# A change to a kernel

A Trainium2 kernel in Tile. Each change is traced through the code before it is run; then its result is given, and at the end why.

## The inputs

From the reference program:

~~~python
D_MODEL = 2048
BATCH = 1
SEQ = 512
DEPTH = 1
CHUNK = 64
PLE_DIM = 256
EPS = 1e-6
A_HEADS = 8
A_HEAD_DIM = 128
A_WIDTH = A_HEADS * A_HEAD_DIM
IDX_HEADS = 16
IDX_DIM = 64
TOPK_MAX = 256
R_HEADS = 8
R_KEY_DIM = 128
R_VAL_DIM = 128
R_WIDTH = R_HEADS * R_VAL_DIM
ROPE_BASE = 10000.0
N_BUCKETS = 32
MAX_DISTANCE = 128
SPLITS = (A_WIDTH, A_WIDTH, A_WIDTH, A_WIDTH,
          IDX_HEADS * IDX_DIM, IDX_DIM, IDX_HEADS,
          R_HEADS * R_KEY_DIM, R_HEADS * R_KEY_DIM,
          R_WIDTH, R_WIDTH,
          D_MODEL, D_MODEL)
IN_WIDTH = int(sum(SPLITS))
SPLIT_POINTS = tuple(int(s) for s in np.cumsum(SPLITS)[:-1])
kernel_name = 'hybrid_dsa_retention_gated_block'
_drawn_inputs = setup_inputs
def setup_inputs(seed: int = 0) -> dict:
    key = jax.random.key(seed)
    ks = jax.random.split(key, 14)
    f32 = jnp.float32
    x = jax.random.normal(ks[0], (BATCH, SEQ, D_MODEL), f32)
    p = jax.random.normal(ks[1], (DEPTH, BATCH, SEQ, PLE_DIM), f32)
    offsets = jax.random.randint(ks[2], (BATCH, 1), 0, 64) * CHUNK
    positions = (offsets + jnp.arange(SEQ)[None, :]).astype(jnp.int32)
    w_in = jax.random.normal(ks[3], (DEPTH, D_MODEL, IN_WIDTH), f32) * D_MODEL ** -0.5
    norm_gain = 1.0 + 0.02 * jax.random.normal(ks[4], (DEPTH, D_MODEL), f32)
    w_a_out = jax.random.normal(ks[5], (DEPTH, A_WIDTH, D_MODEL), f32) * A_WIDTH ** -0.5
    w_b_out = jax.random.normal(ks[6], (DEPTH, R_WIDTH, D_MODEL), f32) * R_WIDTH ** -0.5
    w_o = jax.random.normal(ks[7], (DEPTH, D_MODEL, D_MODEL), f32) * D_MODEL ** -0.5
    ret_gn_gain = 1.0 + 0.02 * jax.random.normal(ks[8], (DEPTH, R_WIDTH), f32)
    w_ple = jax.random.normal(ks[9], (DEPTH, PLE_DIM, D_MODEL), f32) * PLE_DIM ** -0.5
    w_ple_gate = jax.random.normal(ks[10], (DEPTH, D_MODEL, D_MODEL), f32) * D_MODEL ** -0.5
    rel_bias = 0.5 * jax.random.normal(ks[11], (N_BUCKETS, A_HEADS), f32)
    final_gain = 1.0 + 0.02 * jax.random.normal(ks[12], (D_MODEL,), f32)
    return {'x': x, 'p': p, 'positions': positions, 'w_in': w_in, 'norm_gain': norm_gain,
            'w_a_out': w_a_out, 'w_b_out': w_b_out, 'w_o': w_o, 'ret_gn_gain': ret_gn_gain,
            'w_ple': w_ple, 'w_ple_gate': w_ple_gate, 'rel_bias': rel_bias,
            'final_gain': final_gain}
def setup_inputs(seed=0):
    import zlib
    import numpy as np
    out = dict(_drawn_inputs(seed))
    spreads = {}
    factors = {'norm_gain': 4.383, 'ret_gn_gain': 8.0, 'rel_bias': 3.247, 'final_gain': 2.908}
    for name, (base, spread) in spreads.items():
        noise = np.random.default_rng([zlib.crc32(name.encode()), seed]).standard_normal(out[name].shape)
        drawn = base * np.exp(spread * noise) if base else spread * noise
        out[name] = __import__('jax').numpy.asarray(drawn.astype(out[name].dtype))
    for name, factor in factors.items():
        out[name] = (out[name] * factor).astype(out[name].dtype)
    return out
~~~

## The kernel

This version passes the check below. Parts that the changes do not touch are left out, as marked.

~~~python
import collections
import contextlib
import heapq
import math
import concourse.bass as bass
import concourse.tile as tile
from concourse import mybir
F32 = mybir.dt.float32
F32R = mybir.dt.float32r
BF = mybir.dt.bfloat16
I32 = mybir.dt.int32
AF = mybir.ActivationFunctionType
OP = mybir.AluOpType
L = 512
D = 2048
KT = D // 128
NH = 8
NT = L // 128
EPS = 1e-6
NEG = -1e30
TOFF = [0, 128, 384, 768]
JOFF = [0, 512, 1024]
IOFF = [0, 0, 256, 640]
TWO_PI_INV = 1.0 / (2.0 * math.pi)
ROUND = 12582912.0
PI_A, PI_B = 6.25, 0.03125
PI_C = 0.00193500518798828125
PI_D = 2.0 * math.pi - PI_A - PI_B - PI_C
PI_CLAMP = 3.1415925
def block_kernel(tc, xT, pT, posb, posq, w_in, w_v, w_ik, w_a, w_b, w_o, w_ple, w_gate,
                 w_gt, w_pt, fgb, tab, gains, cst, dec, out, out_a, out_b):
    nc = tc.nc
    pe, dve, act, pool, sp = nc.tensor, nc.vector, nc.scalar, nc.gpsimd, nc.sync
    with contextlib.ExitStack() as ctx:
        cp = ctx.enter_context(tc.tile_pool(name="consts", bufs=1))
        up = ctx.enter_context(tc.tile_pool(name="slots", bufs=U_BUFS))
        bp = ctx.enter_context(tc.tile_pool(name="big", bufs=BIG_BUFS))
        wp = ctx.enter_context(tc.tile_pool(name="weights", bufs=W_BUFS))
        sm = ctx.enter_context(tc.tile_pool(name="small", bufs=8))
        pp = ctx.enter_context(tc.tile_pool(name="psum", bufs=8, space=bass.MemoryType.PSUM))
        dp = ctx.enter_context(tc.tile_pool(name="dram", bufs=1, space=bass.MemoryType.DRAM))
        if MANUAL:
            ctx.enter_context(tc.manual_schedule())
        def U(name, dt=F32):
            return up.tile([128, L], dt, name=name, tag="u")
        def B(name, dt=F32):
            return bp.tile([128, 1280], dt, name=name, tag="b")
        def P(name):
            return pp.tile([128, L], F32, name=name, tag="p")
        def S(name, n):
            return sm.tile([128, n], F32, name=name, tag=f"s{n}")
        def tok(t):
            return slice(128 * t, 128 * t + 128)
        units = []
        loaded = {}
        state = {"raw": 0, "split": 0}
        pool_units = []
        def block(src, chunks, cols=128):
            ids, k0 = [], 0
            for nk in chunks:
                ids.append(len(units))
                units.append((src, k0, nk, cols))
                k0 += nk
            return ids
        def view(t, nk, cols):
            return t.rearrange("p a c -> p (a c)")[:, 0:nk * cols].rearrange("p (a c) -> p a c", c=cols)
        def load_to(n):
            while state["raw"] < min(n, len(units)):
                i = state["raw"]
                src, k0, nk, cols = units[i]
                if nk * cols <= L and i < 4:
                    t = U("wraw4").rearrange("p (a c) -> p a c", c=128)
                else:
                    t = wp.tile([128, 8, 128], F32, name="wraw", tag="wraw", bufs=RAW_BUFS)
                sp.dma_start(view(t, nk, cols), src[:, k0:k0 + nk, :])
                loaded[i] = t
                state["raw"] += 1
        def split_to(n):
            while state["split"] < min(n, len(units)):
                i = state["split"]
                load_to(i + 1)
                _, _, nk, cols = units[i]
                raw = view(loaded[i], nk, cols)
                if nk * cols == L:
                    h, l = (U(n, F32R).rearrange("p (a c) -> p a c", c=cols) for n in ("wh4", "wl4"))
                else:
                    h, l = (view(wp.tile([128, 8, 128], F32R, name=n, tag=n), nk, cols) for n in ("wh", "wl"))
                act.activation(h, raw, AF.Copy)
                e = pool if nk * cols == 1024 and any(a <= i < b for a, b in pool_units) else dve
                later(1 if e is dve else 2, lambda e=e, l=l, raw=raw, h=h: e.tensor_sub(l, raw, h.bitcast(F32)))
                loaded[i] = (h, l)
                state["split"] += 1
        todo = collections.deque()
        bg = collections.deque()
        soon = []
        tick = [0, 0]
        def later(n, f):
            if n <= 0:
                return f()
            tick[1] += 1
            heapq.heappush(soon, (tick[0] + n, tick[1], f))
        def step():
            tick[0] += 1
            while soon and soon[0][0] <= tick[0]:
                heapq.heappop(soon)[2]()
            if todo:
                f = todo.popleft()
                if f is not None:
                    f()
            elif bg and tick[0] % BG_RATE == 0:
                bg.popleft()()
        def drain():
            while todo or soon:
                step()
        def ksteps(ids):
            return [(i, k) for i in ids for k in range(units[i][2])]
        def gemms(jobs, ahead=None):
            pss = [P(j[4]) for j in jobs]
            seqs = [ksteps(j[0]) for j in jobs]
            n = len(seqs[0])
            for s in range(n):
                for ps, seq, (_, w, parts, c, _) in zip(pss, seqs, jobs):
                    i, k = seq[s]
                    if k == 0:
                        split_to(i + (ahead or AHEAD))
                        load_to(i + AHEAD + LOADS)
                    h, l = loaded[i]
                    a, b = parts[s][0][:, c], parts[s][1][:, c]
                    o = ps[:w.stop - w.start, c]
                    pe.matmul(o, h[:, k, w], a, start=(s == 0), stop=False)
                    pe.matmul(o, h[:, k, w], b, start=False, stop=False)
                    pe.matmul(o, l[:, k, w], a, start=False, stop=(s == n - 1))
                    step()
            return pss
        ALL = slice(0, L)
        def gemm(ids, parts, name, c=ALL):
            return gemms([(ids, slice(0, 128), parts, c, name)])[0]
        K8 = (8, 8)
        col = lambda g, m: w_in[g + m]
        AQ, AK, AZ, IQ, RQ, RK, RZ, GA, GB = 0, 8, 16, 24, 32, 40, 48, 56, 72
        u_ik = block(w_ik, (2, 2, 4, 4, 4), 208)
        u_iq = [None] + [block(col(IQ, m), K8) for m in range(1, 8)]
        u_r, u_rv = [], []
        for h in range(NH):
            if h % 4 == 0:
                u_rv.append(block(w_v[h // 4], (2,) * 8, 512))
            u_r.append([block(col(g, h), K8) for g in (RQ, RK)])
        u_rz = [block(col(RZ, h), K8) for h in range(NH)]
        u_c1 = [(block(col(GB, m), K8), block(w_b[m], (8,))) for m in range(16)]
        u_a, u_av = [], []
        for h in range(NH):
            if h % 4 == 0:
                u_av.append(block(w_v[2 + h // 4], (2,) * 8, 512))
            u_a.append([block(col(g, h), K8) for g in (AQ, AK)])
        u_az = [block(col(AZ, h), K8) for h in range(NH)]
        u_c2 = [(block(col(GA, m), K8), block(w_a[m], (8,))) for m in range(16)]
        u_d = [block(w_o[m], K8) for m in range(16)]
        pool_units.extend((u[0][0][0] + 4, u[-1][1][-1] + 11) for u in (u_r, u_a))
        u_e = [(block(w_gate[m], K8), block(w_ple[m], (2,))) for m in range(MF)]
        u_t = block(w_gt[0], (2,) * 4 + (1,) * 8, 512), block(w_pt[0], (1, 1), 512)
        g_sb = cp.tile([128, 40], F32, name="g_sb")
        sp.dma_start(g_sb, gains)
        ng, fg, gn = g_sb[:, 0:16], g_sb[:, 16:32], g_sb[:, 32:40]
        xs = []
        for k in range(KT):
            if k in (1, 2, 4, 8, 12):
                load_to(state["raw"] + 1)
            if k < 10:
                t = U("xk")
                sp.dma_start(t, xT[:, k, :])
                xs.append(t)
            elif k % 2 == 0:
                t = B("xk2")
                sp.dma_start(t[:, 0:1024].rearrange("p (a c) -> p a c", a=2), xT[:, k:k + 2, :])
                xs += [t[:, 0:512], t[:, 512:1024]]
        cs = cp.tile([128, 130], F32, name="cs")
        ident, invf, halfpi = cs[:, 0:128], cs[:, 128:129], cs[:, 129:130]
        pos_i = U("pos_i", I32)
        posq_i = cp.tile([128, 128], I32, name="posq_i")
        tb = cp.tile([128, 65], F32, name="tb")
        ones = cp.tile([128, 128], F32, name="ones")
        dve.memset(ones, 1.0)
        mhalf = cp.tile([128, 16], F32, name="mhalf")
        dve.memset(mhalf, -0.5)
        hparts = []
        acc = [None, None]
        def rms_acc(src, k, c=ALL):
            sq = U("sq")
            act.activation(sq[:, c], src, AF.Square)
            i = k % 2
            if acc[i] is None:
                acc[i] = sq
            else:
                (pool, dve)[i].tensor_add(acc[i][:, c], acc[i][:, c], sq[:, c])
        warm = cp.tile([128, L], BF, name="warm")
        dve.memset(warm, 0.0)
        wact = cp.tile([128, 16], F32, name="wact")
        act.activation(wact, mhalf, AF.Copy)
        ps_w = P("ps_warm")
        for i in range(WARM):
            pe.matmul(ps_w, warm[:, 0:128], warm, start=(i == 0), stop=(i == WARM - 1))
        def x_split(k):
            h = U("hh", F32R)
            l = U("hl", F32R)
            act.activation(h, xs[k], AF.Copy, scale=ng[:, k:k + 1])
            dve.scalar_tensor_tensor(l, xs[k], ng[:, k:k + 1], h.bitcast(F32), op0=OP.mult, op1=OP.subtract)
            hparts.append((h, l))
        def rstd_nat(name, ts=range(NT)):
            ps = P("ps_ms")
            for t in ts:
                pe.matmul(ps[:, t:t + 1], acc[0][:, tok(t)], ones[:, 0:1], start=True, stop=True)
            r = cp.tile([128, NT], F32, name=name)
            c = slice(ts[0], ts[-1] + 1)
            dve.tensor_scalar(r[:, c], ps[:, c], 1.0 / D, EPS, op0=OP.mult, op1=OP.add)
            pool.tensor_tensor(r[:, c], r[:, c], mhalf[:, c], op=OP.pow)
            return r
        def bcast(r, name, ts=range(NT)):
            ps = P("ps_bc")
            for t in ts:
                pe.matmul(ps[:, tok(t)], r[:, t:t + 1].to_broadcast([128, 128]), ident, start=True, stop=True)
            o = U(name)
            c = slice(128 * ts[0], 128 * ts[-1] + 128)
            act.activation(o[:, c], ps[:, c], AF.Copy)
            return o, ps
        x_split(0)
        split_to(1)
        step()
        x_split(1)
        split_to(2)
        step()
        sp.dma_start(cs, cst)
        sp.dma_start(pos_i, posb)
        sp.dma_start(posq_i, posq)
        sp.dma_start(tb, tab)
        for k in range(2, KT):
            todo.append(lambda k=k: x_split(k))
            if k in (4, 5):
                todo.append(None)
            if k == 11:
                todo.extend([None] * 5)
        for k in range(KT):
            todo.extend([lambda k=k: rms_acc(xs[k], k), None])
        ps_ikw, ps_iq0 = gemms([(u_ik, slice(0, 80), hparts, ALL, "ps_ikw"),
                                (u_ik, slice(80, 208), hparts, slice(128, L), "ps_iq")], 2)
        def iq_split(ps):
            ta = U("ta", F32R)
            tz = U("tz", F32R)
            act.activation(ta[0:64, 128:], ps[0:64, 128:], AF.Copy)
            act.activation(tz[64:128, 128:], ps[64:128, 128:], AF.Copy)
            dve.tensor_sub(ta[64:128, 128:], ps[0:64, 128:], ta[0:64, 128:].bitcast(F32))
            dve.tensor_sub(tz[0:64, 128:], ps[64:128, 128:], tz[64:128, 128:].bitcast(F32))
            return ta, tz
        R = {}
        kraw = U("kraw")
        act.activation(kraw[:80, :], ps_ikw[:80, :], AF.Copy)
        ix = iq_split(ps_iq0)
        def f_sum():
            dve.tensor_add(acc[0], acc[0], acc[1])
        def f_rnat():
            R["nat"] = rstd_nat("r_nat")
            acc[0] = acc[1] = None
            r2w = cp.tile([128, NT], F32, name="r2w")
            dve.tensor_mul(r2w, R["nat"], R["nat"])
            dve.tensor_scalar(r2w, r2w, 2.0 ** -5, None, op0=OP.mult)
            R["r2w"] = r2w
        wq = cp.tile([128, NT, 16], F32, name="wq")
# ... lines 267 to 284 left out
        def f_keys2():
            kn, kmv, krs = R["k"]
            kd = U("kd")
            for t in range(NT):
                c = slice(128 * t, 128 * t + 64)
                for s in range(2):
                    dve.tensor_scalar(kd[:, 128 * t + 64 * s:128 * t + 64 * s + 64], kn[:, c],
                                      kmv[:, 2 * t:2 * t + 1], krs[:, t:t + 1], op0=OP.subtract, op1=OP.mult)
            R["kd"] = kd
        def f_keys3():
            ps = P("ps_kT")
            for t in range(NT):
                pe.transpose(ps[:, tok(t)], R["kd"][:, tok(t)], ident)
            ikh = U("ikh", F32R)
            ikl = U("ikl", F32R)
            act.activation(ikh, ps, AF.Copy)
            dve.tensor_sub(ikl, ps, ikh.bitcast(F32))
            R["ik"] = ikh, ikl
        relf = U("relf")
        thr = cp.tile([128, 128], F32, name="thr")
        d3 = cp.tile([128, 3, 32], BF, name="d3")
        def f_bcast():
            R["b"] = bcast(R["nat"], "r_b")[0]
        def f_pos():
# ... lines 309 to 314 left out
            dl = cp.tile([128, 32], F32, name="dl")
# ... lines 316 to 320 left out
        def f_rope1():
            ang = U("ang")
            dve.tensor_copy(ang, pos_i)
            dve.tensor_scalar(ang, ang, invf, None, op0=OP.mult)
            kk = U("kk")
            dve.tensor_scalar(kk, ang, TWO_PI_INV, ROUND, op0=OP.mult, op1=OP.add)
            dve.tensor_scalar(kk, kk, ROUND, None, op0=OP.subtract)
            R["ang"], R["kk"] = ang, kk
        def f_turns(i):
            ang = R["ang"]
            for c in (PI_A, PI_B, PI_C, PI_D)[2 * i:2 * i + 2]:
                dve.scalar_tensor_tensor(ang, R["kk"], -c, ang, op0=OP.mult, op1=OP.add)
            if i:
                dve.tensor_scalar(ang, ang, PI_CLAMP, -PI_CLAMP, op0=OP.min, op1=OP.max)
        def f_rope2():
            ang = R["ang"]
            st = U("st")
            act.activation(st, ang, AF.Sin)
            dve.scalar_tensor_tensor(ang, ang, -1.0, ang, op0=OP.mult, op1=OP.max)
            ct = U("ct")
            act.activation(ct, ang, AF.Sin, scale=-1.0, bias=halfpi)
            R["ct"], R["st"] = ct, st
        def f_rope3():
            ct, st, r_b = R["ct"], R["st"], R["b"]
            dve.tensor_mul(ct, ct, r_b)
            dve.tensor_mul(st[0:64, :], st[0:64, :], r_b[0:64, :])
            dve.scalar_tensor_tensor(st[64:128, :], st[64:128, :], -1.0, r_b[64:128, :], op0=OP.mult, op1=OP.mult)
# ... lines 348 to 371 left out
        def index_tile(m, ix):
            todo.extend(N3)
            for s in range(2):
                for t in range(1, NT):
                    todo.append(lambda s=s, t=t: index_score(2 * m + s, ix[s], t))
# ... lines 377 to 380 left out
        mneg = cp.tile([128, 1280], BF, name="mneg")
        def f_masks():
            for t in range(1, NT):
                o = IOFF[t] + 128 * t + 64
                dve.memset(R["isc"][0:64, o:o + 64], -3.2e38)
            dve.memset(mneg[:, 0:128], 0.0)
            dve.memset(mneg[0:64, 64:128], NEG)
        todo.append(f_masks)
        def topk_round(t, last):
            a = R["isc"][:, IOFF[t]:IOFF[t] + 128 * (t + 1)]
            m8 = S("m8", 8)
            dve.max(m8, a)
            dve.match_replace(out=a, in_to_replace=m8, in_values=a, imm_value=-3.39e38)
            if last:
                dve.tensor_scalar(mneg[:, TOFF[t]:TOFF[t] + 128 * (t + 1)], a, -3.3e38, NEG,
                                  op0=OP.is_gt, op1=OP.mult)
        scr = dp.tile([NH, 128, 1280], F32, name="scr")
        bias_e = {}
        def bias_mask(g, j):
            ln = 128 * (g // 8 + 1)
            if j == 0:
                bias_e[g] = []
            mk = U("mk", BF)
            q = 4 * g + j
            dve.tensor_scalar(mk[:, :ln], relf[:, :ln], thr[:, q:q + 1], None, op0=OP.is_ge)
            bias_e[g].append(mk)
# ... lines 407 to 426 left out
        for r in range(16):
            for t in range(1, NT):
                bg.append(lambda r=r, t=t: topk_round(t, r == 15))
        def split(src, name, lag=0):
            h = U(name + "h", F32R)
            l = U(name + "l", F32R)
            later(lag, lambda: act.activation(h, src, AF.Copy))
            later(lag and lag + 1, lambda: dve.tensor_sub(l, src, h.bitcast(F32)))
            return h, l
        def three(o, lhs, rhs, cl, cr):
            pe.matmul(o, lhs[0][:, cl], rhs[0][:, cr], start=True, stop=False)
            pe.matmul(o, lhs[0][:, cl], rhs[1][:, cr], start=False, stop=False)
            pe.matmul(o, lhs[1][:, cl], rhs[0][:, cr], start=False, stop=True)
        def values(ids, name):
            pss = [P("ps_vn") for _ in range(NT)]
            seq = ksteps(ids)
# ... lines 443 to 456 left out
            return vs
        def flip(dst, src, n, pairs):
            d = dst[:, 0:128 * n].rearrange("p (t q) -> p t q", q=128)
            f = src[:, 0:128 * n].rearrange("p (t q) -> p t q", q=128)
            for i in pairs:
                a, b = divmod(i, 4)
                dve.transpose(out=d[32 * a:32 * a + 32, :, 32 * b:32 * b + 32],
                              in_=f[32 * b:32 * b + 32, :, 32 * a:32 * a + 32])
        yTs = []
        def rotate(ps):
            a = U("ra")
            b = U("rb")
            ct, st = R["ct"], R["st"]
            dve.tensor_mul(a, ps, ct)
            dve.tensor_mul(b[0:64, :], ps[64:128, :], st[64:128, :])
            dve.tensor_mul(b[64:128, :], ps[0:64, :], st[0:64, :])
            dve.tensor_add(a, a, b)
            return a
        def retention_head(h, vs):
# ... lines 476 to 485 left out
            E = {}
            def scores():
                ps = P("ps_rs")
                for t in range(NT):
                    pe.matmul(ps[:, tok(t)], sk[:, tok(t)], sq[:, tok(t)], start=True, stop=True)
                at = U("at")
                dve.tensor_mul(at.rearrange("p (t q) -> p t q", t=NT), ps.rearrange("p (t q) -> p t q", t=NT),
                               dect[:, None, 0:128].to_broadcast([128, NT, 128]))
                E["at"] = at
            def keys(i):
                if i == 0:
                    E["kn"] = U("kn")
                if i < 4:
                    flip(E["kn"], sk, 3, range(4 * i, 4 * i + 4))
                else:
                    act.activation(E["kn"][:, 0:384], E["kn"][:, 0:384], AF.Copy, scale=dect[:, 256:257])
            def states():
                ps = P("ps_kv")
                for t in range(3):
                    pe.matmul(ps[:, tok(t)], E["kn"][:, tok(t)], vs[t][:, hc], start=True, stop=True)
                st = U("state")
                act.activation(st[:, 0:128], ps[:, 0:128], AF.Copy)
                for t in (1, 2):
                    dve.scalar_tensor_tensor(st[:, tok(t)], st[:, tok(t - 1)], g128, ps[:, tok(t)],
                                             op0=OP.mult, op1=OP.add)
                E["s"] = st
            def values_out(t):
                if t == 0:
                    E["py"] = P("ps_y")
                    E["st"] = S("gst", 24)
                    E["mv"] = S("gmv", 8)
                o = E["py"][:, tok(t)]
                pe.matmul(o, E["at"][:, tok(t)], vs[t][:, hc], start=True, stop=(t == 0))
                if t:
                    pe.matmul(o, qd[:, tok(t - 1)], E["s"][:, tok(t - 1)], start=False, stop=True)
# ... lines 521 to 530 left out
            def scale():
                mv, rs = E["mv"], E["rs"]
                yn = U("yn")
                for t in range(NT):
                    dve.tensor_scalar(yn[:, tok(t)], E["py"][:, tok(t)], mv[:, 2 * t:2 * t + 1], rs[:, t:t + 1],
                                      op0=OP.subtract, op1=OP.mult)
                E["yn"] = yn
            def back(i):
                if i == 0:
                    yTs.append(U("yT"))
                if i < 4:
                    flip(yTs[h], E["yn"], NT, range(4 * i, 4 * i + 4))
                else:
                    act.activation(yTs[h], yTs[h], AF.Copy, scale=gn[:, h:h + 1])
# ... lines 545 to 552 left out
        def gated(uz, y, name):
            ps = gemm(uz, hparts, "ps_z")
            z = U("z")
            dve.tensor_mul(z, ps, R["b"])
            later(1, lambda: act.activation(z, z, AF.Silu))
            later(2, lambda: pool.tensor_mul(z, z, y()))
            return split(z, name, 4)
        bparts = []
        for h in range(NH):
            bparts.append(gated(u_rz[h], lambda h=h: yTs[h], "b"))
        def merge_gate(ug, uw, parts):
            pg = gemm(ug, hparts, "ps_g")
            s = U("sg")
            dve.tensor_mul(s, pg, R["b"])
            later(1, lambda: act.activation(s, s, AF.Sigmoid))
            return s
        mb = []
# ... lines 570 to 579 left out
        def attention_head(h, vs):
# ... lines 581 to 594 left out
            E = {}
# ... lines 596 to 605 left out
            def values_split():
                vh, vl = U("avh", F32R), U("avl", F32R)
                for j in range(NT - 1):
                    act.activation(vh[:, tok(j)], vs[j][:, hc], AF.Copy)
                for j in range(NT - 1):
                    dve.tensor_sub(vl[:, tok(j)], vs[j][:, hc], vh[:, tok(j)].bitcast(F32))
                E["v"] = vh, vl
            def exps():
                nm = S("nm", 4)
                dve.tensor_scalar(nm, mx, -1.0, None, op0=OP.mult)
                for t in range(NT):
                    lg = bm[:, TOFF[t]:TOFF[t] + 128 * (t + 1)]
                    act.activation(lg, lg, AF.Exp, bias=nm[:, t:t + 1], accum_out=sums[:, t:t + 1])
            def normalize():
                ri = S("ri", 4)
                dve.reciprocal(ri, sums)
                E["pn"] = B("pn")
                pn = E["pn"].rearrange("p (a c) -> p a c", c=128)
                for t in range(NT):
                    n = min(t + 1, 3)
                    src = bm[:, TOFF[t]:TOFF[t] + 128 * n].rearrange("p (a c) -> p a c", c=128)
                    dve.tensor_scalar(pn[:, t:t + 3 * n - 2:3, :], src, ri[:, t:t + 1], None, op0=OP.mult)
                dve.tensor_scalar(pn[:, 7, :], bm[:, 1152:1280], ri[:, 3:4], None, op0=OP.mult)
            def turn(i):
                if i < 8:
                    flip(bm, E["pn"], 10, (2 * i, 2 * i + 1))
                    return
                if i == 8:
                    E["p"] = B("pth", F32R), B("ptl", F32R)
                pth, ptl = E["p"]
                c = slice(0, 512) if i % 2 == 0 else slice(512, 1280)
                if i < 10:
                    act.activation(pth[:, c], bm[:, c], AF.Copy)
                else:
                    dve.tensor_sub(ptl[:, c], bm[:, c], pth[:, c].bitcast(F32))
            seq = [(0, 0, 0)] + [(a, b, j) for j in range(1, NT - 1) for a, b in ((0, 0), (0, 1), (1, 0))] \
                + [(0, 0, 3), (0, 1, 0), (1, 0, 0)]
            def outs(n):
                if n == 0:
                    E["po"] = P("ps_o")
                po = E["po"]
                for i in range(3 * n, min(3 * n + 3, len(seq))):
                    a, b, j = seq[i]
                    if j == NT - 1:
                        pe.matmul(po[:, 384:], vs[j][:, hc], bm[:, 896:1024], start=False, stop=False)
                    else:
                        pe.matmul(po[:, 128 * j:], E["v"][a][:, tok(j)], E["p"][b][:, JOFF[j]:JOFF[j] + L - 128 * j],
                                  start=(i == 0), stop=(i == len(seq) - 1))
                if n == 3:
                    oT = U("oT")
                    act.activation(oT, po, AF.Copy)
                    oTs.append(oT)
            todo.extend([None] * 2 + [values_split])
            todo.extend([lambda t=t: logits(t) for t in range(NT)])
            todo.extend([exps] + [None] * 6 + [normalize])
            todo.extend([None] + [lambda i=i: turn(i) for i in range(8)] + [None] * 4)
            todo.extend([lambda i=i: turn(i) for i in range(8, 12)] + [None, None])
            todo.extend([lambda n=n: outs(n) for n in range(4)])
        for h in range(NH):
            if h % 4 == 0:
                av = values(u_av[h // 4], "av")
            attention_head(h, av)
        aparts = []
        for h in range(NH):
            aparts.append(gated(u_az[h], lambda h=h: oTs[h], "a"))
        mparts = [None] * 16
        def m_split(m):
            mparts[m] = split(mb[m], "m", 1)
        for m in range(16):
            s = merge_gate(u_c2[m][0], u_c2[m][1], aparts)
            if m == 15:
                todo.extend([lambda i=i: m_split(i) for i in range(15)])
            pw = gemm(u_c2[m][1], aparts, "ps_w")
            dve.tensor_mul(s, pw, s)
            pool.tensor_add(mb[m], mb[m], s)
        todo.append(None)
        todo.append(lambda: m_split(15))
        rparts = []
        for m in range(16):
            if m % 2 == 0:
                x2 = B("x2")
                sp.dma_start(x2[:, 0:1024].rearrange("p (a c) -> p a c", a=2), xT[:, m:m + 2, :])
            xc = x2[:, 512 * (m % 2):512 * (m % 2) + 512]
            ps = gemm(u_d[m], mparts, "ps_d")
            dve.tensor_add(xc, ps, xc)
            rparts.append(split(xc, "r", 1))
        pparts = []
        p2 = B("p2")
        sp.dma_start(p2[:, 0:1024].rearrange("p (a c) -> p a c", a=2), pT)
        for k in range(2):
            pparts.append(split(p2[:, 512 * k:512 * k + 512], "p"))
        ys = []
        A, C3 = slice(0, 384), slice(384, 512)
        rn, fgn = U("rn"), U("fgn")
        sp.dma_start(fgn, fgb)
        ypair = {}
        def residual(m):
            if m < 6:
                y = U("y")
            else:
                if m % 2 == 0:
                    ypair[m // 2] = B("y2")
                y = ypair[m // 2][:, L * (m % 2):L * (m % 2) + L]
            h, l = rparts[m]
            pool.tensor_add(y, h.bitcast(F32), l.bitcast(F32))
            ys.append(y)
        def finish_y(m, s, pw, c):
            y = ys[m]
            dve.tensor_mul(s[:, c], pw[:, c], s[:, c])
            dve.tensor_add(y[:, c], y[:, c], s[:, c])
            rms_acc(y[:, c], m, c)
            act.activation(y[:, c], y[:, c], AF.Copy, scale=fg[:, m:m + 1])
        for m in range(MF):
            pg = gemm(u_e[m][0], rparts, "ps_pg")
            s = U("sg")
            act.activation(s, pg, AF.Sigmoid)
            residual(m)
            pw = gemm(u_e[m][1], pparts, "ps_pw")
            finish_y(m, s, pw, ALL)
        r3 = cp.tile([128, 3], F32, name="r3")
        def b_sum():
            dve.tensor_add(acc[0], acc[0], acc[1])
        def b_rms():
            ps = P("ps_mb")
            pe.matmul(ps[:, 0:1], acc[0][:, C3], ones[:, 0:1], start=True, stop=True)
            dve.tensor_scalar(r3[:, 2:3], ps[:, 0:1], 1.0 / D, EPS, op0=OP.mult, op1=OP.add)
        def turn_r():
            ps = P("ps_rn")
            for j in range(4):
                pe.transpose(ps[:, tok(j)], ys[MF + j][:, C3], ident)
            act.activation(rn, ps, AF.Copy)
        todo.extend([lambda j=j: residual(MF + j) for j in range(4)])
        todo.extend([None] * 6 + [b_sum] + [None] * 5 + [b_rms, None, None, turn_r])
        def wide(ids, parts, pss, ms, natural):
            seq = ksteps(ids)
            for s, (i, k) in enumerate(seq):
                if k == 0:
                    split_to(i + AHEAD)
                    load_to(i + AHEAD + LOADS)
                h, l = loaded[i]
                c = C3 if natural else A
                a, b = parts[s][0][:, c], parts[s][1][:, c]
                first, last = s == 0, s == len(seq) - 1
                for ps, j in zip(pss, ms):
                    if natural:
                        pe.matmul(ps, a, h[:, k], start=first, stop=False)
                        pe.matmul(ps, a, l[:, k], start=False, stop=False)
                        pe.matmul(ps, b, h[:, k], start=False, stop=last)
                    else:
                        pe.matmul(ps[:, A], h[:, k, tok(j)], a, start=first, stop=False)
                        pe.matmul(ps[:, A], h[:, k, tok(j)], b, start=False, stop=False)
                        pe.matmul(ps[:, A], l[:, k, tok(j)], a, start=False, stop=last)
                    step()
        pgs = [P("ps_pg") for _ in range(4)]
        wide(u_t[0], rparts, pgs, range(4), False)
        sg = [U("sg") for _ in range(4)]
        for j in range(4):
            act.activation(sg[j][:, A], pgs[j][:, A], AF.Sigmoid)
        for j in range(4):
            pw = P("ps_pw")
            wide(u_t[1], pparts, [pw], [j], False)
            y = ys[MF + j]
            dve.tensor_mul(sg[j][:, A], pw[:, A], sg[j][:, A])
            (pool if j % 2 else dve).tensor_add(y[:, A], y[:, A], sg[j][:, A])
            act.activation(sg[j][:, A], y[:, A], AF.Square)
        for j in range(4):
            dve.tensor_add(acc[0][:, A], acc[0][:, A], sg[j][:, A])
            y = ys[MF + j]
            act.activation(y[:, A], y[:, A], AF.Copy, scale=fg[:, MF + j:MF + j + 1])
        F = {}
        def a_rms():
            F["ra"] = rstd_nat("ra", range(3))
        def a_bc():
            F["ba"] = bcast(F["ra"], "ba", range(3))
        def a_out(m):
            e, b = (pool, F["ba"][0]) if m in (0, 3, 6, 9, 12) else (dve, F["ba"][1])
            e.tensor_mul(ys[m][:, A], ys[m][:, A], b[:, A])
            if m < 6:
                sp.dma_start(out[:, m, A], ys[m][:, A])
            elif m % 2:
                t = ypair[m // 2][:, 0:2 * L].rearrange("p (a c) -> p a c", a=2)
                o = out[:, m - 1:m + 1, A] if m < MF else out_a[:, m - MF - 1:m - MF + 1, :]
                sp.dma_start(o, t[:, :, A])
        todo.extend([None] * 5 + [a_rms] + [None] * 3 + [a_bc])
        todo.extend([lambda m=m: (a_out(m), a_out(m + 1)) for m in range(0, 16, 2)])
        pg, pw = P("ps_tg"), P("ps_tw")
        wide(u_t[0], rparts, [pg], [0], True)
        s = U("sg")
        act.activation(s, pg, AF.Sigmoid)
        wide(u_t[1], pparts, [pw], [0], True)
        drain()
        sq = U("sq")
        for i in range(2):
            c = slice(256 * i, 256 * i + 256)
            dve.tensor_mul(s[:, c], pw[:, c], s[:, c])
            dve.tensor_add(s[:, c], s[:, c], rn[:, c])
            act.activation(sq[:, c], s[:, c], AF.Square, accum_out=r3[:, i:i + 1])
        e = r3[:, 2:3]
        for k in range(2):
            dve.scalar_tensor_tensor(e, r3[:, k:k + 1], 1.0 / D, e, op0=OP.mult, op1=OP.add)
        rl = cp.tile([128, 1], F32, name="rl")
        pool.tensor_tensor(rl, e, mhalf[:, 0:1], op=OP.pow)
        dve.tensor_mul(s, s, fgn)
        bb = [P("ps_b3") for _ in range(2)]
        for b in bb:
            pe.matmul(b[:, 0:128], rl.to_broadcast([128, 128]), ident, start=True, stop=True)
        act.activation(s, s, AF.Copy, scale=rl)
        sp.dma_start(out_b, s)
        b3 = U("b3")
        act.activation(b3[:, 0:128], bb[0][:, 0:128], AF.Copy)
        for q in range(MF // 4):
            o = U("yo")
            for i in range(4):
                m = 4 * q + i
                if i == 3:
                    pool.tensor_mul(o[:, tok(i)], ys[m][:, C3], b3[:, 0:128])
                else:
                    dve.tensor_mul(o[:, tok(i)], ys[m][:, C3], bb[1][:, 0:128])
            sp.dma_start(out[:, 4 * q:4 * q + 4, C3], o.rearrange("p (a c) -> p a c", a=4))
MF = 12
U_BUFS = 71
BIG_BUFS = 5
W_BUFS = 4
RAW_BUFS = 3
AHEAD = 4
LOADS = 2
BG_RATE = 2
WARM = 10
MANUAL = True
THR = [None, -90, -63, -45, -31, -22, -15, -11, -7, -6, -5, -4, -3, -2, -1, 0,
       1, 2, 3, 4, 5, 6, 7, 8, 12, 16, 23, 32, 46, 64, 91]
ROW = [15, 14, 13, 12, 11, 10, 9, 8, 7, 6, 5, 4, 3, 2, 1, 0,
       17, 18, 19, 20, 21, 22, 23, 24, 25, 26, 27, 28, 29, 30, 31]
def _layout(x, p, positions, w_in, norm_gain, w_a_out, w_b_out, w_o, ret_gn_gain,
            w_ple, w_ple_gate, rel_bias, final_gain):
    import numpy as np
    f32 = np.float32
    def tiles(w, c=128):
        k, n = w.shape
        return np.ascontiguousarray(w.reshape(k // 128, 128, n // c, c).transpose(2, 1, 0, 3))
    def chans(v):
        return v.reshape(-1, 128).T
    w = np.asarray(w_in)[0]
    o = {}
    o["xT"] = np.ascontiguousarray(np.asarray(x)[0].T.reshape(KT, 128, L).transpose(1, 0, 2))
    o["pT"] = np.ascontiguousarray(np.asarray(p)[0, 0].T.reshape(2, 128, L).transpose(1, 0, 2))
    pos = np.asarray(positions)[0]
    o["posb"] = np.ascontiguousarray(np.broadcast_to(pos[None, :], (128, L)))
    o["posq"] = np.ascontiguousarray(np.repeat(pos.reshape(128, 4).T, 32, axis=0))
    o["w_in"] = np.concatenate([tiles(w[:, a:b]) for a, b in
                                ((0, 2048), (3072, 5120), (5200, 7248), (8272, 13392))])
    o["w_v"] = np.concatenate([tiles(w[:, a:a + 1024], 512) for a in (7248, 2048)])
    o["w_ik"] = np.ascontiguousarray(
        np.concatenate([w[:, 5120:5200], w[:, 4096:4224]], axis=1).reshape(KT, 128, 208).transpose(1, 0, 2))
    o["w_a"] = tiles(np.asarray(w_a_out)[0])
    o["w_b"] = tiles(np.asarray(w_b_out)[0])
    o["w_o"] = tiles(np.asarray(w_o)[0])
    o["w_ple"] = tiles(np.asarray(w_ple)[0])
    o["w_gate"] = tiles(np.asarray(w_ple_gate)[0])
    o["w_gt"] = tiles(np.asarray(w_ple_gate)[0][:, 1536:], 512)
    o["w_pt"] = tiles(np.asarray(w_ple)[0][:, 1536:], 512)
    o["fgb"] = np.ascontiguousarray(np.broadcast_to(np.asarray(final_gain)[None, 1536:], (128, 512)))
    tab = np.asarray(rel_bias)
    t = np.zeros((128, 65), f32)
    for q in range(4):
        for b in range(31):
            t[32 * q + b, 8 * q:8 * q + 8] = tab[ROW[b]]
            if b:
                t[32 * q + b, 32 + 8 * q:40 + 8 * q] = tab[ROW[b - 1]]
        t[32 * q:32 * q + 32, 64] = [-1e9] + THR[1:] + [1e9]
    o["tab"] = t
    o["gains"] = np.ascontiguousarray(np.concatenate(
        [chans(np.asarray(norm_gain)[0]), chans(np.asarray(final_gain)), chans(np.asarray(ret_gn_gain)[0])], axis=1))
    c = np.zeros((128, 130), f32)
    c[:, :128] = np.eye(128)
    c[:, 128] = np.tile((10000.0 ** (-np.arange(64) / 64.0)).astype(f32), 2)
# ... lines 882 to 891 left out
    o["dec"] = dec.astype(f32)
    return o
OUTS = {"y": (128, MF, L), "ya": (128, 16 - MF, 384), "yb": (128, 512)}
def _assemble(y, ya, yb):
    import numpy as np
    def rows(t):
        return t.transpose(2, 1, 0).reshape(t.shape[2], -1)
    last = np.concatenate([rows(ya), yb])
    return np.concatenate([rows(y), last], axis=1)[None]
def kernel(**inputs):
    import numpy as np
    import concourse.bacc as bacc
    from concourse.bass_utils import run_bass_kernel_spmd
    arrays = _layout(**inputs)
    nc = bacc.Bacc("TRN2", target_bir_lowering=False, num_devices=1, dynamic_dma_scratch_size=1024)
    args = [nc.dram_tensor(n, a.shape, mybir.dt.from_np(a.dtype), kind="ExternalInput").ap()
            for n, a in arrays.items()]
    for n, shape in OUTS.items():
        args.append(nc.dram_tensor(n, shape, F32, kind="ExternalOutput").ap())
    with tile.TileContext(nc) as tc:
        block_kernel(tc, *args)
    r = run_bass_kernel_spmd(nc, [arrays], core_ids=[0])
    return _assemble(*(np.asarray(r.results[0][n]) for n in OUTS))
~~~

## The check

Each version is built for the chip and then run in the instruction-level simulator with its race detector on. The run must end, and the outputs must be finite and agree with the reference within bounds. A version can fail by a data race, a semaphore race, a deadlock, NaN or inf, wrong values, a read of memory that it has not written, or a refusal by the build. The simulator fills memory that was never written with NaN and refuses most reads of bytes that still belong to an earlier tile. Tile gives a tile its slot at its first write; tiles of one tag take their slots in the order in which the code first writes them, while other ready work may be reordered; a deadlock over slots is found when the kernel is built.

## Change 1, to the kernel above

~~~diff
--- before.py
+++ after.py
@@ -51,43 +51,64 @@
             return sm.tile([128, n], F32, name=name, tag=f"s{n}")
         def tok(t):
             return slice(128 * t, 128 * t + 128)
+        raws = []
         units = []
         loaded = {}
+        raw_tiles = {}
+        unfinished = {}
         state = {"raw": 0, "split": 0}
         pool_units = []
+        def raw(src, k0, nk, cols):
+            raws.append((src, k0, nk, cols))
+            return len(raws) - 1
         def block(src, chunks, cols=128):
             ids, k0 = [], 0
             for nk in chunks:
                 ids.append(len(units))
-                units.append((src, k0, nk, cols))
+                units.append((raw(src, k0, nk, cols), None, nk, cols))
                 k0 += nk
             return ids
+        def block_pair(src1, src2):
+            w11, w12 = raw(src1, 0, 8, 128), raw(src2, 0, 8, 128)
+            w22, w21 = raw(src2, 8, 8, 128), raw(src1, 8, 8, 128)
+            first = len(units)
+            for r, add in ((w11, None), (w11, w12), (w11, w22), (w21, None), (w12, w22), (w11, w21), (w22, None)):
+                units.append((r, add, 8, 128))
+            return list(range(first, first + 7))
         def view(t, nk, cols):
             return t.rearrange("p a c -> p (a c)")[:, 0:nk * cols].rearrange("p (a c) -> p a c", c=cols)
         def load_to(n):
-            while state["raw"] < min(n, len(units)):
+            need = max((r for u in units[:n] for r in u[:2] if r is not None), default=-1) + 1
+            while state["raw"] < need:
                 i = state["raw"]
-                src, k0, nk, cols = units[i]
+                src, k0, nk, cols = raws[i]
                 if nk * cols <= L and i < 4:
                     t = U("wraw4").rearrange("p (a c) -> p a c", c=128)
                 else:
                     t = wp.tile([128, 8, 128], F32, name="wraw", tag="wraw", bufs=RAW_BUFS)
                 sp.dma_start(view(t, nk, cols), src[:, k0:k0 + nk, :])
-                loaded[i] = t
+                raw_tiles[i] = t
                 state["raw"] += 1
         def split_to(n):
             while state["split"] < min(n, len(units)):
                 i = state["split"]
                 load_to(i + 1)
-                _, _, nk, cols = units[i]
-                raw = view(loaded[i], nk, cols)
+                r, add, nk, cols = units[i]
+                raw = view(raw_tiles[r], nk, cols)
+                if add is not None:
+                    if r in unfinished:
+                        unfinished.pop(r)()
+                    dve.tensor_add(raw, raw, view(raw_tiles[add], nk, cols))
                 if nk * cols == L:
                     h, l = (U(n, F32R).rearrange("p (a c) -> p a c", c=cols) for n in ("wh4", "wl4"))
                 else:
                     h, l = (view(wp.tile([128, 8, 128], F32R, name=n, tag=n), nk, cols) for n in ("wh", "wl"))
                 act.activation(h, raw, AF.Copy)
                 e = pool if nk * cols == 1024 and any(a <= i < b for a, b in pool_units) else dve
-                later(1 if e is dve else 2, lambda e=e, l=l, raw=raw, h=h: e.tensor_sub(l, raw, h.bitcast(F32)))
+                def rest(e=e, l=l, raw=raw, h=h):
+                    e.tensor_sub(l, raw, h.bitcast(F32))
+                unfinished[r] = rest
+                later(1 if e is dve else 2, lambda r=r, f=rest: unfinished.pop(r)() if unfinished.get(r) is f else None)
                 loaded[i] = (h, l)
                 state["split"] += 1
         todo = collections.deque()
@@ -135,6 +156,70 @@
         ALL = slice(0, L)
         def gemm(ids, parts, name, c=ALL):
             return gemms([(ids, slice(0, 128), parts, c, name)])[0]
+        LO, HI = slice(0, 256), slice(256, 512)
+        PRODUCTS = ("a11", "s1", "s2", "a12", "s3", "a22", "s4")
+        def gemm_pair(ids, X, done):
+            p, r, q, q2 = (P("ps_" + n) for n in ("p", "r", "q", "u"))
+            E = {}
+            def copy(n):
+                if n == 0:
+                    E["s12"], E["s3"], E["o1"], E["o2"] = U("s12"), U("s3"), U("o1"), U("o2")
+                d = (E["s12"][:, LO], E["s12"][:, HI], E["s3"][:, LO])[n]
+                act.activation(d, p[:, LO], AF.Copy)
+            after = {
+                0: lambda: copy(0),
+                2: lambda: copy(1),
+                3: lambda: dve.tensor_add(E["o1"][:, LO], q[:, LO], E["s12"][:, LO]),
+                4: lambda: (copy(2), dve.tensor_sub(E["o2"][:, HI], r[:, LO], E["s3"][:, LO])),
+                5: lambda: dve.tensor_add(E["o1"][:, HI], q2[:, LO], E["s3"][:, LO]),
+                6: lambda: (dve.tensor_sub(E["o2"][:, LO], r[:, LO], E["s12"][:, HI]), done(E["o1"], E["o2"])),
+            }
+            for n, i in enumerate(ids):
+                split_to(i + AHEAD)
+                load_to(i + AHEAD + LOADS)
+                h, l = loaded[i]
+                o = (p, r, p, q, p, q2, r)[n][:, LO]
+                fresh = n in (0, 1, 3, 5)
+                for k in range(8):
+                    a, b = X[PRODUCTS[n]][k]
+                    pe.matmul(o, h[:, k], a, start=(fresh and k == 0), stop=False, skip_group_check=True)
+                    pe.matmul(o, h[:, k], b, start=False, stop=False, skip_group_check=True)
+                    pe.matmul(o, l[:, k], a, start=False, stop=(k == 7), skip_group_check=True)
+                    if k % 2:
+                        step()
+                if n in after:
+                    after[n]()
+        def combos(lo, hi, name):
+            X = {n: [None] * 8 for n in PRODUCTS}
+            def parts(src, dst_cols, h, l):
+                act.activation(h[:, dst_cols], src, AF.Copy)
+                dve.tensor_sub(l[:, dst_cols], src, h[:, dst_cols].bitcast(F32))
+            def pack(n):
+                return U(name + n + "h", F32R), U(name + n + "l", F32R)
+            A = {}
+            def a11(k):
+                if k % 2 == 0:
+                    A[k // 2] = pack("a")
+                h, l = A[k // 2]
+                c = slice(256 * (k % 2), 256 * (k % 2) + 256)
+                parts(lo(k)[:, LO], c, h, l)
+                X["a11"][k] = h[:, c], l[:, c]
+            T = {}
+            def sums(k):
+                x, y = lo(k), hi(k)
+                t1, t2 = U("t1"), U("t2")
+                dve.tensor_sub(t1[:, LO], x[:, HI], y[:, HI])
+                dve.tensor_sub(t1[:, HI], t1[:, LO], x[:, LO])
+                dve.tensor_sub(t2[:, LO], x[:, LO], x[:, HI])
+                dve.tensor_add(t2[:, HI], y[:, LO], t1[:, HI])
+                T[k] = t1, t2
+            def rest(k, n):
+                src, names = ((T[k][0], ("s1", "s2")), (hi(k), ("a12", "a22")), (T[k][1], ("s3", "s4")))[n]
+                h, l = pack(names[0])
+                parts(src, slice(0, 512), h, l)
+                for m, c in zip(names, (LO, HI)):
+                    X[m][k] = h[:, c], l[:, c]
+            return X, lambda k: a11(k), lambda k: sums(k), lambda k, n: rest(k, n)
         K8 = (8, 8)
         col = lambda g, m: w_in[g + m]
         AQ, AK, AZ, IQ, RQ, RK, RZ, GA, GB = 0, 8, 16, 24, 32, 40, 48, 56, 72
@@ -153,10 +238,12 @@
                 u_av.append(block(w_v[2 + h // 4], (2,) * 8, 512))
             u_a.append([block(col(g, h), K8) for g in (AQ, AK)])
         u_az = [block(col(AZ, h), K8) for h in range(NH)]
-        u_c2 = [(block(col(GA, m), K8), block(w_a[m], (8,))) for m in range(16)]
-        u_d = [block(w_o[m], K8) for m in range(16)]
+        PAIRED = [m + 8 * i for m in range(8) for i in range(2)]
+        u_c2 = {m: (block(col(GA, m), K8), block(w_a[m], (8,))) for m in PAIRED}
+        u_p = [block(w_ple[:, 8 * q:8 * q + 8], (8,)) for q in range(MF // 4)]
+        u_d = [block_pair(w_o[m], w_o[m + 8]) for m in range(8)]
         pool_units.extend((u[0][0][0] + 4, u[-1][1][-1] + 11) for u in (u_r, u_a))
-        u_e = [(block(w_gate[m], K8), block(w_ple[m], (2,))) for m in range(MF)]
+        u_e = [block(w_gate[m], K8) for m in range(MF)]
         u_t = block(w_gt[0], (2,) * 4 + (1,) * 8, 512), block(w_pt[0], (1, 1), 512)
         g_sb = cp.tile([128, 40], F32, name="g_sb")
         sp.dma_start(g_sb, gains)
@@ -668,32 +755,65 @@
         aparts = []
         for h in range(NH):
             aparts.append(gated(u_az[h], lambda h=h: oTs[h], "a"))
-        mparts = [None] * 16
-        def m_split(m):
-            mparts[m] = split(mb[m], "m", 1)
-        for m in range(16):
-            s = merge_gate(u_c2[m][0], u_c2[m][1], aparts)
-            if m == 15:
-                todo.extend([lambda i=i: m_split(i) for i in range(15)])
-            pw = gemm(u_c2[m][1], aparts, "ps_w")
-            dve.tensor_mul(s, pw, s)
-            pool.tensor_add(mb[m], mb[m], s)
-        todo.append(None)
-        todo.append(lambda: m_split(15))
-        rparts = []
-        for m in range(16):
-            if m % 2 == 0:
-                x2 = B("x2")
-                sp.dma_start(x2[:, 0:1024].rearrange("p (a c) -> p a c", a=2), xT[:, m:m + 2, :])
-            xc = x2[:, 512 * (m % 2):512 * (m % 2) + 512]
-            ps = gemm(u_d[m], mparts, "ps_d")
-            dve.tensor_add(xc, ps, xc)
-            rparts.append(split(xc, "r", 1))
         pparts = []
         p2 = B("p2")
         sp.dma_start(p2[:, 0:1024].rearrange("p (a c) -> p a c", a=2), pT)
-        for k in range(2):
-            pparts.append(split(p2[:, 512 * k:512 * k + 512], "p"))
+        Xm, x_a11, x_sums, x_rest = combos(lambda k: mb[k], lambda k: mb[k + 8], "m")
+        pws = dp.tile([MF, 128, L], F32, name="pws")
+        for m in PAIRED:
+            s = merge_gate(u_c2[m][0], u_c2[m][1], aparts)
+            if m == 14:
+                for k in range(2):
+                    pparts.append(split(p2[:, 512 * k:512 * k + 512], "p"))
+            if m == 15:
+                todo.extend([None] + [lambda k=k: x_a11(k) for k in range(7)])
+                todo.extend([lambda k=k, f=f: f(k) for k in range(7)
+                             for f in (x_sums, lambda k: x_rest(k, 0), lambda k: x_rest(k, 1), lambda k: x_rest(k, 2))])
+            pw = gemm(u_c2[m][1], aparts, "ps_w")
+            dve.tensor_mul(s, pw, s)
+            dve.tensor_add(mb[m], mb[m], s)
+        for m in range(MF):
+            i = u_p[m // 4][0]
+            if m % 4 == 0:
+                split_to(i + AHEAD)
+                load_to(i + AHEAD + LOADS)
+            h, l = loaded[i]
+            ps = P("ps_pw")
+            for k in range(2):
+                a, b = pparts[k]
+                w = 2 * (m % 4) + k
+                pe.matmul(ps, h[:, w], a, start=(k == 0), stop=False)
+                pe.matmul(ps, h[:, w], b, start=False, stop=False)
+                pe.matmul(ps, l[:, w], a, start=False, stop=(k == 1))
+                if m == 1 and k == 0:
+                    x_a11(7)
+                step()
+            t = U("pw")
+            act.activation(t, ps, AF.Copy)
+            sp.dma_start(pws[m], t)
+        todo.extend([lambda f=f: f(7) for f in
+                     (x_sums, lambda k: x_rest(k, 0), lambda k: x_rest(k, 1), lambda k: x_rest(k, 2))])
+        rt = {}
+        rparts = [None] * 16
+        def r_split(m):
+            rparts[m] = split(rt[m], "r", 1)
+        for m in range(8):
+            if m < 5:
+                x2 = B("x2")
+                xc = x2[:, 0:512], x2[:, 512:1024]
+            else:
+                xc = U("x1"), U("x2")
+            for i in range(2):
+                sp.dma_start(xc[i], xT[:, m + 8 * i, :])
+                rt[m + 8 * i] = xc[i]
+            def done(o1, o2, xc=xc):
+                dve.tensor_add(xc[0], xc[0], o1)
+                dve.tensor_add(xc[1], xc[1], o2)
+            if m == 7:
+                todo.extend([None] * 14 + [lambda k=k: r_split(k) for k in (0, 1, 2, 3, 4, 5, 6, 8, 9, 10, 11, 12, 13, 14)])
+            gemm_pair(u_d[m], Xm, done)
+        r_split(7)
+        r_split(15)
         ys = []
         A, C3 = slice(0, 384), slice(384, 512)
         rn, fgn = U("rn"), U("fgn")
@@ -716,11 +836,12 @@
             rms_acc(y[:, c], m, c)
             act.activation(y[:, c], y[:, c], AF.Copy, scale=fg[:, m:m + 1])
         for m in range(MF):
-            pg = gemm(u_e[m][0], rparts, "ps_pg")
+            pw = U("pwl")
+            sp.dma_start(pw, pws[m])
+            pg = gemm(u_e[m], rparts, "ps_pg")
             s = U("sg")
             act.activation(s, pg, AF.Sigmoid)
             residual(m)
-            pw = gemm(u_e[m][1], pparts, "ps_pw")
             finish_y(m, s, pw, ALL)
         r3 = cp.tile([128, 3], F32, name="r3")
         def b_sum():
@@ -823,10 +944,10 @@
                     dve.tensor_mul(o[:, tok(i)], ys[m][:, C3], bb[1][:, 0:128])
             sp.dma_start(out[:, 4 * q:4 * q + 4, C3], o.rearrange("p (a c) -> p a c", a=4))
 MF = 12
-U_BUFS = 71
+U_BUFS = 68
 BIG_BUFS = 5
-W_BUFS = 4
-RAW_BUFS = 3
+W_BUFS = 3
+RAW_BUFS = 6
 AHEAD = 4
 LOADS = 2
 BG_RATE = 2
@@ -860,7 +981,8 @@
     o["w_a"] = tiles(np.asarray(w_a_out)[0])
     o["w_b"] = tiles(np.asarray(w_b_out)[0])
     o["w_o"] = tiles(np.asarray(w_o)[0])
-    o["w_ple"] = tiles(np.asarray(w_ple)[0])
+    o["w_ple"] = np.ascontiguousarray(
+        np.asarray(w_ple)[0].reshape(2, 128, 16, 128).transpose(1, 2, 0, 3).reshape(128, 32, 128))
     o["w_gate"] = tiles(np.asarray(w_ple_gate)[0])
     o["w_gt"] = tiles(np.asarray(w_ple_gate)[0][:, 1536:], 512)
     o["w_pt"] = tiles(np.asarray(w_ple)[0][:, 1536:], 512)
~~~

### Trace

1. The hunks, in order:
   - Unit bookkeeping: `raws`, `raw_tiles` and `unfinished` are added, and `block_pair` makes seven units from four raw loads. `split_to` may add one raw into another in place (tag `wraw`).
   - `gemm_pair` and `combos`: four PSUM tiles of tag `p` and many `U` tiles. There is one `step()` per two k, so 4 steps per unit.
   - Unit lists: `u_c2` as a dict, `u_p`, `u_d` as pairs, `u_e` without the ple block.
   - Merge phase: paired order, the `pws` DRAM tile, and `x_sums`/`x_rest` put in `todo`.
   - Gate loop: `pw` comes back by DMA from `pws`.
   - Constants: `U_BUFS` 71→68, `W_BUFS` 4→3, `RAW_BUFS` 3→6, with `AHEAD` still 4.
   - Host: `w_ple` relaid.

2. Host `w_ple`: `reshape(2,128,16,128).transpose(1,2,0,3)` gives (p, m, k, c), flattened to index 2m+k. `w_ple[:, 8*q:8*q+8]` holds m = 4q..4q+3, and `w = 2 * (m % 4) + k` picks it. For m=5, k=1: q=1, w=3, global index 11 = 2·5+1. This is right.

3. Is the seven-product algebra right? Write x1, x2 for the LO and HI tokens of the first K half and y1, y2 for the second. Then s1=x2−y2, s2=s1−x1, s3=x1−x2, s4=y1+s2. The in-place weights are w11, w11+w12, w11+w12+w22, w21, w12+w22, the sum of all four, and w22.
   - `p` after n=0 is P=x1w11, after n=2 is U=P+s2(w11+w12+w22), and after n=4 is V=x2w11−y2(w11+w12+w22).
   - o1 LO = q+P = x1w11+y1w21.
   - o1 HI = y2·(all)+V = x2w11+y2w21.
   - o2 HI = s1(w11+w12)−V = x2w12+y2w22.
   - o2 LO = r−U with r = s1(w11+w12)+s4w22, giving x1w12+y1w22.
   
   All four are right. `fresh` is true for n=0,1,3,5, and n=2, 4, 6 continue banks `p`, `p`, `r` with no other group between them in those banks. The PSUM page of the Trainium skill says that a matmul without `first_mm` adds where the written bit is set, and it allows a synchronised read in mid-group, so `copy` is legal on the chip.

4. Are raw tiles changed before the last reader? Unit 1 adds w12 into w11 while unit 0's `tensor_sub(l, raw, h)` may still be delayed. `if r in unfinished: unfinished.pop(r)()` emits it first. The later heap entry tests `unfinished.get(r) is f` and skips. w12 is read by unit 1 before unit 4 changes it. w22 is read by units 2, 4 and 6 and is itself never changed. This closes.

5. Raw slots: a pair uses four. At index 2, `load_to(i+6)` brings the next pair's w11 (fifth slot), at index 3 its w12 (sixth). At index 4 its w22 needs a slot of the current pair; w11's last reader is unit 5's sub, split at index 2 and emitted one step later. Six slots suffice.

6. `W_BUFS = 3` now bounds tags `wh` and `wl`. At unit i, k=0, `split_to(i + AHEAD)` splits up to i+3. The live weight tiles are then i, i+1, i+2, i+3: four for three slots. In the old code, i+3 took the slot of i−1, whose matmuls were already emitted. Now `act.activation(h, raw, AF.Copy)` for i+3 needs the slot of unit i, which is freed only after the last matmul of unit i, emitted later on PE. Is that only a stall? It is harmless as long as no matmul of unit i depends on ACT or DVE work emitted after that activation. That question needs a place in the code where unit i's own operands are produced during unit i.

7. Such a place is sought in the paired phase by counting steps. At m == 15, `todo` receives 1 None + 7 `x_a11` + 28 items = 36. The `w_a` gemm for m=15 has one chunk of 8 k, so 8 steps: None and `x_a11(0..6)`. The ple loop has MF=12 times 2 = 24 steps: 24 items, leaving k=6's four. Direct `x_a11(7)` runs in it. Then four more items are appended for k=7, so eight remain at `gemm_pair(u_d[0])`. Unit n=0 has 4 steps, taking k=6's items. Unit n=1 has 4 steps, at k=1,3,5,7: `x_sums(7)`, `x_rest(7,0)`, `x_rest(7,1)`, `x_rest(7,2)`.

8. Unit n=1 multiplies `X["s1"][k]`. `X["s1"][7]` is set by `x_rest(7,0)` after k=3, so Python finds it non-None at k=7. Its bytes are written by `act.activation(h[:, dst_cols], src, AF.Copy)` and by the DVE sub. Both are emitted in the middle of unit n=1, after that unit's `split_to(i + AHEAD)`.

9. The queues at unit n=1 (call it unit j+1):
   - ACT: activation of `wh` j+4, needing the slot of j+1; later the copy for s1[7].
   - DVE: the l-sub for j+4 fires at the first step (`later(1, ...)`; its `pool_units` ranges end before `u_d`), waiting on that `wh`. The step runs `soon` before the `todo` item, so `x_sums(7)` sits behind it.
   - PE: k=0..6 can run, then `pe.matmul(o, h[:, 7], a, ...)` waits for s1[7].
   
   The slot of j+1 is freed only after that k=7 matmul. So PE waits for ACT (and DVE), and ACT waits for PE. The cycle is closed.

10. Could another free slot break it? `wh` slots hold j+1, j+2, j+3; the ones before are already reused. All are [128,8,128] full-size tiles of the same tag, and first writes go in code order, so j+4 cannot go elsewhere. Could ACT take the s1[7] copy first? `MANUAL = True` enters `tc.manual_schedule()`, which points to emitted order on each engine, and the Trainium skill gives ScalarE and VectorE strict FIFO queues. Only a builder that reorders these would escape.

11. Earlier instances are likely too. In attention, `turn(8..11)` (ACT, DVE) and `outs` (PE) lie 3 to 9 steps apart and 38 items are queued per head, so a shared 8-step unit can occur. Parts of `attention_head` and `values` are left out, so the exact alignment is not settled; step 9 does not need it.

12. Remaining places. `pws` is written by SP DMA from `t` and read back on SP through a tracked DRAM tile, so the dependency is recorded. The `rparts` entries 7 and 15 are set by direct `r_split` before the gate loop. In bytes per partition, `wraw` grows by 3·4096 = 12288, `wh`+`wl` shrink by 8192 and `U` by 3·2048 = 6144: a net fall of 2048. Space is not a concern.

13. Weighing: the arithmetic, the in-place sums and the layout hold. The fault is that `W_BUFS = 3` no longer covers `AHEAD = 4`, and in the first pair a unit's own operand is produced behind the blocked weight copy. The forecast is a slot deadlock, most likely found at build; a reordering builder is the one way out.

Verdict before the run: it deadlocks (chance of passing: 9 in 100).

### Result

The version deadlocked.

~~~text
DeadlockException: Deadlock detected!
Tile wh_1856 (needed by I-1858, InstActivation from kernel.py::106) is waiting for a slot of tag 'wh' (without tag= or offset=, a tile's tag is its name) of pool 'weights' (bufs=3); all of that tag's slots are held by wh_1696, wh_1749, wh_1810.
If the tiles on a line above must be live at the same time, raise bufs= for their tag or give some of them another tag.
  line 1033, in kernel: with tile.TileContext(nc) as tc:
~~~

## Trying a fix

Step 6 found it: wh_1856 is the fourth weight tile, and wh_1696, wh_1749 and wh_1810 hold all three slots, likely at one of step 11's earlier places. The tail's `u_t[0]` also keeps four such tiles; 68 `U` slots cover neither its `sg` tiles nor `pparts` at m=14.

~~~diff
--- before.py
+++ after.py
@@ -763,5 +763,5 @@
         for m in PAIRED:
             s = merge_gate(u_c2[m][0], u_c2[m][1], aparts)
-            if m == 14:
+            if m == 15:
                 for k in range(2):
                     pparts.append(split(p2[:, 512 * k:512 * k + 512], "p"))
@@ -945,8 +945,8 @@
             sp.dma_start(out[:, 4 * q:4 * q + 4, C3], o.rearrange("p (a c) -> p a c", a=4))
 MF = 12
-U_BUFS = 68
+U_BUFS = 69
 BIG_BUFS = 5
-W_BUFS = 3
-RAW_BUFS = 6
+W_BUFS = 4
+RAW_BUFS = 4
 AHEAD = 4
 LOADS = 2
~~~

Four `wh` slots let each copy follow emitted matmuls. Four raw slots hold a pair, and earlier units free them for the next. The pools total what the passing kernel used. After the last gate `hparts` is free for `pparts`; the tail counts 65 `U` tiles plus four `sg`, exactly 69. The risk is an earlier phase, partly left out, that needs 70 or 71, or a miscount by one. That leaves a fair chance of passing. Chance of passing: 66 in 100.

The patched version passed the check.

The pass bears out the shortage of `wh` slots. The guess that the build stopped at "one of step 11's earlier places" does not hold if the ids follow code order, as shown below. It does not test the `U_BUFS` and `RAW_BUFS` edits or the moved `pparts` split alone. The 69 tail tiles recount from printed lines, but that `pparts` lacks slots at m=14 rests on a guess that `mb` holds 16 `U` tiles. The patch cures the fault for the check and was not run on a chip. It gives up two raw prefetch slots and the earlier `pparts` split.

## Why change 1 failed

At k == 0 of unit i, `split_to(i + (ahead or AHEAD))` emits weight copies through unit i+3, so with three slots the copy for unit i+3 waits for the last matmul of unit i. That follows from the code's slot arithmetic. The wait becomes a deadlock where PE work up to that matmul needs a result that ACT or DVE can give only behind the copy. Before the change both were 4, and a copy took the slot of unit i−1, whose matmuls were all emitted. By the printed lines the tail has a second rule: `U_BUFS` must cover every `U` tile live together there. No run showed that shortage.

On a chip. The build stops while the instructions are being ordered, so no program exists and nothing reaches a chip.

The trace in hindsight. Step 6 decided it: four live weight tiles for three slots. Its condition is too narrow. "harmless as long as no matmul of unit i depends on ACT or DVE work" leaves out other PE work that `step()` emits among unit i's matmuls, which holds up unit i's last matmul just as well. Looking only for "unit i's own operands" led the search to the paired phase.

The place is wrong. If ids follow code order, I-1858 precedes even attention: the `gemm` and `gemms` blocks before `u_a` alone give 96 + 110·24 = 2736 matmuls. Likely a queued index or retention item closes the cycle; lines of both phases are left out, so which one is not settled. Step 11's "In attention" misses the place for the same reason and rested partly on left-out lines. The step counts of 7 and 8 and the cycle of 9 recount correctly, but the failing run stopped before reaching them. Step 10's reading of `manual_schedule` was a guess; the builder did not escape the cycle that it met.

The trace named no second fault. Step 12 weighed the bytes but did not count the tiles live at once. In the tail, `u_t[0]` is read by two `wide` calls, which holds four `wh` tiles, and 65 `U` tiles plus four `sg` exceed 68. Step 5's six raw slots do suffice, but the patched version passed with four. Its pass agrees with steps 2 to 4 on layout, algebra and in-place sums.

To carry over. When a change lowers the buffer count of a prefetched tag, compare it with the prefetch distance in the code (`W_BUFS` against `AHEAD`). If it is smaller, look for PE work up to the current unit's last matmul, queued items included, that needs results emitted after the prefetch copy, starting from the earliest phase that uses the tag. Then count the tiles of each lowered tag that any phase keeps live together, as the tail does for a second read.
